# A change to a kernel

A Trainium2 kernel in raw Bass for eight cores. Each change is traced through the code before it is run; then its result is given, and at the end why.

## The inputs

From the reference program:

~~~python
D_MODEL = 1024
BATCH = 8
SEQ = 4096
DEPTH = 2
N_HEADS = 8
HEAD_DIM = 64
V_DIM = 2 * HEAD_DIM
ATTN_WIDTH = N_HEADS * 2 * HEAD_DIM
C_CONV = D_MODEL
CONV_K = 31
D_FF = 256 * ((8 * D_MODEL // 3 + 255) // 256)
Q_BLOCK = 128
EPS = 1e-6
IN_COLS = 2 * C_CONV + 3 * ATTN_WIDTH + 2 * D_MODEL
SPLIT_POINTS = [2 * C_CONV,
                2 * C_CONV + ATTN_WIDTH,
                2 * C_CONV + 2 * ATTN_WIDTH,
                2 * C_CONV + 3 * ATTN_WIDTH,
                2 * C_CONV + 3 * ATTN_WIDTH + D_MODEL]
kernel_name = "hybrid_conformer_conv_diff_attn_macaron"
def setup_inputs(seed: int = 0) -> dict:
    key = jax.random.key(seed)
    ks = jax.random.split(key, 24)
    f32 = jnp.float32
    def w(k, shape, fan_in):
        return jax.random.normal(k, shape, f32) * (fan_in ** -0.5)
    def gain(k, shape):
        return 1.0 + 0.02 * jax.random.normal(k, shape, f32)
    def bias(k, shape):
        return 0.02 * jax.random.normal(k, shape, f32)
    return {
        "x": jax.random.normal(ks[0], (BATCH, SEQ, D_MODEL), f32),
        "ffn1_norm": gain(ks[1], (DEPTH, D_MODEL)),
        "ffn1_w_in": w(ks[2], (DEPTH, D_MODEL, 2 * D_FF), D_MODEL),
        "ffn1_w_out": w(ks[3], (DEPTH, D_FF, D_MODEL), D_FF),
        "mix_norm": gain(ks[4], (DEPTH, D_MODEL)),
        "w_in": w(ks[5], (DEPTH, D_MODEL, IN_COLS), D_MODEL),
        "conv_dw": w(ks[6], (DEPTH, CONV_K, C_CONV), CONV_K),
        "conv_dw_b": bias(ks[7], (DEPTH, C_CONV)),
        "conv_ln_g": gain(ks[8], (DEPTH, C_CONV)),
        "conv_ln_b": bias(ks[9], (DEPTH, C_CONV)),
        "conv_w_out": w(ks[10], (DEPTH, C_CONV, D_MODEL), C_CONV),
        "q_norm": gain(ks[11], (DEPTH, HEAD_DIM)),
        "k_norm": gain(ks[12], (DEPTH, HEAD_DIM)),
        "lam_q": 0.1 * jax.random.normal(ks[13], (DEPTH, 2, HEAD_DIM), f32),
        "lam_k": 0.1 * jax.random.normal(ks[14], (DEPTH, 2, HEAD_DIM), f32),
        "attn_subln": gain(ks[15], (DEPTH, V_DIM)),
        "attn_w_out": w(ks[16], (DEPTH, ATTN_WIDTH, D_MODEL), ATTN_WIDTH),
        "w_out": w(ks[17], (DEPTH, D_MODEL, D_MODEL), D_MODEL),
        "ffn2_norm": gain(ks[18], (DEPTH, D_MODEL)),
        "ffn2_w_in": w(ks[19], (DEPTH, D_MODEL, 2 * D_FF), D_MODEL),
        "ffn2_w_out": w(ks[20], (DEPTH, D_FF, D_MODEL), D_FF),
    }
~~~

## The kernel

This version passes the check below. Parts that the changes do not touch are left out, as marked.

~~~python
import numpy as np
from contextlib import ExitStack
import concourse.bass as bass
import concourse.mybir as mybir
from concourse.bass_utils import run_bass_kernel_spmd
F32 = mybir.dt.float32
BF16 = mybir.dt.bfloat16
AF = mybir.ActivationFunctionType
ALU = mybir.AluOpType
D = 1024
KC = 8
DFF = 2816
MC = 22
T = 512
NH = 8
CK = 31
HALO = CK - 1
EPS = 1e-6
IN_COLS = 7168
N_CORES = 8
NSLOT = 9
SLOT_W = 2048
NPT = 6
NKV = 5
C_F1 = 0
C_MIX = 8
C_F2 = 16
C_DW = 24
C_DWB = C_DW + 8 * CK
C_LNG = C_DWB + 8
C_LNB = C_LNG + 8
C_QN = C_LNB + 8
C_KN = C_QN + 1
C_SUB = C_KN + 1
C_LQ = C_SUB + 1
C_LK = C_LQ + 128
NCV = C_LK + 128
class Buf:
    __slots__ = ("name", "w", "r")
    def __init__(self, name):
        self.name = name
        self.w = None
        self.r = {}
class DSem:
    __slots__ = ("sem", "count", "last")
    def __init__(self, sem):
        self.sem = sem
        self.count = 0
        self.last = None
class Op:
    __slots__ = ("eng", "fn", "deps", "sig", "sem", "val", "dsem", "ndma")
class Prog:
    ENGS = ("pe", "act", "dve", "pool", "sp")
    def __init__(self):
        self.ops = {e: [] for e in self.ENGS}
        self.dsems = []
    def add(self, eng, fn, reads=(), writes=(), dsem=None, ndma=1):
# ... lines 58 to 61 left out
        op.ndma = ndma
        op.sig = dsem is not None
        op.sem = None
        op.val = 0
        deps = set()
        for b in reads:
            if b.w is not None:
                deps.add(b.w)
        for b in writes:
            if b.w is not None:
                deps.add(b.w)
            for o in b.r.values():
                deps.add(o)
        if dsem is not None and dsem.last is not None:
            deps.add(dsem.last)
        if eng == "pe":
            deps = {d for d in deps if not (d.eng == "pe" and d.dsem is None)}
        op.deps = list(deps)
        for d in op.deps:
            d.sig = True
        rkey = eng if dsem is None else ("dma", id(op))
        for b in reads:
            b.r[rkey] = op
        for b in writes:
            b.w = op
            b.r = {}
        if dsem is not None:
            dsem.last = op
        self.ops[eng].append(op)
        return op
    def emit(self, nc, block, esem):
        for e in self.ENGS:
            cnt = 0
            for op in self.ops[e]:
                if op.dsem is not None:
                    op.dsem.count += 16 * op.ndma
                    op.sem = op.dsem.sem
                    op.val = op.dsem.count
                elif op.sig:
                    cnt += 1
                    op.sem = esem[e]
                    op.val = cnt
        def run(engine, e, final=None):
            known = {}
            for op in self.ops[e]:
                need = {}
                for d in op.deps:
                    k = id(d.sem)
                    if k not in need or need[k][1] < d.val:
                        need[k] = (d.sem, d.val)
                for k, (sem, val) in need.items():
                    if known.get(k, 0) < val:
                        engine.wait_ge(sem, val)
                        known[k] = val
                res = op.fn(engine)
                if op.dsem is not None:
                    if not isinstance(res, (list, tuple)):
                        res = [res]
                    assert len(res) == op.ndma
                    for ins in res:
                        ins.then_inc(op.dsem.sem, 16)
                elif op.sig:
                    res.then_inc(op.sem, 1)
            if final is not None:
                final(engine)
        def final_sp(engine):
            for ds in self.dsems:
                if ds.count > 0:
                    engine.wait_ge(ds.sem, ds.count)
        @block.tensor
        def _(eng):
            run(eng, "pe")
        @block.scalar
        def _(eng):
            run(eng, "act")
        @block.vector
        def _(eng):
            run(eng, "dve")
        @block.gpsimd
        def _(eng):
            run(eng, "pool")
        @block.sync
        def _(eng):
            run(eng, "sp", final_sp)
def chunk_table():
    out = []
    def cols(name, col, n):
        for c in range(col, col + n, 256):
            out.append((name, c, 256, 0, KC))
    def ffn(w_in, w_out):
        for g in range(MC // 2):
            cols(w_in, 256 * g, 256)
            cols(w_in, DFF + 256 * g, 256)
        for d in range(KC):
            for half in range(2):
                out.append((w_out, 128 * d, 128, 11 * half, 11))
    ffn("ffn1_w_in", "ffn1_w_out")
    ffn("ffn2_w_in", "ffn2_w_out")
    for base in (0, 1024, 2048, 3072, 5120, 6144):
        cols("w_in", base, 1024)
    for f in range(2):
        for half in range(2):
            out.append(("w_in", 4096 + 512 * f, 512, 4 * half, 4))
    for name in ("conv_w_out", "attn_w_out", "w_out"):
        cols(name, 0, D)
    return out
CHUNKS = chunk_table()
CHUNK_ID = {(c[0], c[1], c[3]): k for k, c in enumerate(CHUNKS)}
NCHUNK = len(CHUNKS)
CHUNK_W = [c[2] * c[4] for c in CHUNKS]
CHUNK_O = [sum(CHUNK_W[:k]) for k in range(NCHUNK)]
WTOT = sum(CHUNK_W)
def build_nc(S, depth, dbg=None):
    NT = S // T
    nc = bass.Bass("TRN2", target_bir_lowering=False)
    xT_in = nc.dram_tensor("xT", [D, S], F32, kind="ExternalInput").ap()
    cvec_in = nc.dram_tensor("cvec", [128, depth * NCV], F32, kind="ExternalInput").ap()
    tri_in = nc.dram_tensor("tri", [128, 512], F32, kind="ExternalInput").ap()
    w32 = nc.dram_tensor("w32", [depth, 128, WTOT], F32, kind="ExternalInput").ap()
    w16 = nc.dram_tensor("w16", [depth, 128, WTOT], BF16, kind="Internal").ap()
    yT_out = nc.dram_tensor("yT", [D, S], F32, kind="ExternalOutput").ap()
    xmid = [nc.dram_tensor(f"xmid{l}", [D, S], F32, kind="Internal").ap() for l in range(max(depth - 1, 1))]
    xs = [nc.dram_tensor(f"xs{l}", [D, S], F32, kind="Internal").ap() for l in range(depth)]
    kvs = [nc.dram_tensor(f"kvs{l}", [NH, NT, 128, 2 * T], BF16, kind="Internal").ap() for l in range(depth)]
    P = Prog()
    es = ExitStack()
    bufs = []
    def B(name):
        b = Buf(name)
        bufs.append(b)
        return b
    class Rot:
        def __init__(self, n):
            self.n = n
            self.i = 0
        def next(self):
            k = self.i % self.n
            self.i += 1
            return k
    with es:
        def sb(name, shape, dt):
            return es.enter_context(nc.sbuf_tensor(name, shape, dt))
        def mksem(name):
            return es.enter_context(nc.semaphore(name))
        def dsem(name):
            d = DSem(mksem(name))
            P.dsems.append(d)
            return d
# ... lines 210 to 219 left out
        UW = T + 32
# ... lines 221 to 237 left out
        NKN = 3
# ... lines 239 to 243 left out
        vt_ds = [dsem(f"vt_ds{i}") for i in range(3)]
        kv = [sb(f"kv{i}", [128, 2 * T], BF16) for i in range(NKV)]
        kv_b = [B(f"kv{i}") for i in range(NKV)]
        kv_ds = [dsem(f"kv_ds{i}") for i in range(NKV)]
        pt = [sb(f"pt{i}", [128, 2, T], BF16) for i in range(NPT)]
        pt_b = [B(f"pt{i}") for i in range(NPT)]
        NTMP = 6
        tmp = [sb(f"tmp{i}", [128, T], F32) for i in range(NTMP)]
        tmp_b = [B(f"tmp{i}") for i in range(NTMP)]
        NSQ = 3
        sqb = [sb(f"sqb{i}", [128, T], BF16) for i in range(NSQ)]
        sqb_b = [B(f"sqb{i}") for i in range(NSQ)]
        NTB = 3
# ... lines 257 to 287 left out
        psl = es.enter_context(nc.psum_tensor("psm", [128, T], F32))
        psm = es.enter_context(nc.psum_tensor("psl", [128, T], F32))
        pss = [es.enter_context(nc.psum_tensor(f"pss{i}", [128, 2, T], F32)) for i in range(2)]
        pso = es.enter_context(nc.psum_tensor("pso", [128, 2, T], F32))
        ps = [psl[:], psm[:], pss[0][:, 0, :], pss[0][:, 1, :], pss[1][:, 0, :], pss[1][:, 1, :], pso[:, 0, :], pso[:, 1, :]]
        ps_b = [B(f"ps{i}") for i in range(8)]
        MB = 0
        LB = 1
        OB = [6, 7]
        DENSE = [2, 3, 4, 5, 6, 7]
        cast_ds = [dsem(f"cast_ds{i}") for i in range(4)]
        wst_ds = [dsem(f"wst_ds{i}") for i in range(2)]
        def program(order):
# ... lines 301 to 321 left out
            def cvcol(l, col, n=1):
                return cv[:, l * NCV + col: l * NCV + col + n]
# ... lines 324 to 328 left out
            def cast_weights(l, ks, after=()):
                for k in ks:
                    cols = slice(CHUNK_O[k], CHUNK_O[k] + CHUNK_W[k])
                    P.add("pool", lambda e, cols=cols: e.dma_start(out=w16[l, :, cols], in_=w32[l, :, cols]),
                          reads=list(after), writes=[w16_b[l][k]], dsem=cast_ds[cast_rot.next()])
            def load_into(sl, after=()):
                if order is None or loaded[0] == len(order):
                    return
                n = loaded[0]
# ... lines 338 to 342 left out
                cols = slice(CHUNK_O[k], CHUNK_O[k] + w)
                if l == 0 and u == 0:
                    P.add("pool", lambda e: e.dma_start(out=wslot[sl][:, 0:w], in_=w32[l, :, cols]),
                          reads=list(after), writes=[wslot_b[sl]], dsem=wcast_ds[sl])
                    stored[n] = True
                else:
                    P.add("sp", lambda e: e.dma_start(out=wslot[sl][:, 0:w], in_=w16[l, :, cols]),
                          reads=[w16_b[l][k]], writes=[wslot_b[sl]], dsem=wslot_ds[sl])
                held[n] = sl
            def wnext(l, name, col, row=0):
                k = CHUNK_ID[(name, col, row)]
                n = len(asked)
                asked.append((l, k))
                nn, rows = CHUNKS[k][2], CHUNKS[k][4]
                sl = held.pop(n) if order is not None else 0
                if stored.pop(n, False):
                    w = CHUNK_W[k]
                    cols = slice(CHUNK_O[k], CHUNK_O[k] + w)
                    P.add("sp", lambda e: e.dma_start(out=w16[l, :, cols], in_=wslot[sl][:, 0:w]),
                          reads=[wslot_b[sl]], writes=[w16_b[l][k]], dsem=wst_ds[wst_rot.next()])
                return wslot[sl][:, 0:nn * rows].rearrange("p (a b) -> p a b", a=rows), wslot_b[sl], sl
            def wdone(*ws):
                for w in ws:
                    load_into(w[2])
            def mm(out, lhsT, rhs, start, stop, reads, writes):
                P.add("pe", lambda e: e.matmul(out, lhsT=lhsT, rhs=rhs, start=start, stop=stop), reads=reads, writes=writes)
            def act(out, in_, func, reads, writes, **kw):
                P.add("act", lambda e: e.activation(out=out, in_=in_, func=func, **kw), reads=reads, writes=writes)
            def stt(out, in0, scalar, in1, op0, op1, reads, writes):
                P.add("dve", lambda e: e.scalar_tensor_tensor(out=out, in0=in0, scalar=scalar, in1=in1, op0=op0, op1=op1),
                      reads=reads, writes=writes)
            def tt(out, in0, in1, op, reads, writes):
                P.add("dve", lambda e: e.tensor_tensor(out=out, in0=in0, in1=in1, op=op), reads=reads, writes=writes)
            def rstd_from_mean(ms, ms_buf):
                k = tmp_rot.next()
                act(tmp[k][:], ms, AF.Ln, [ms_buf, const_b], [tmp_b[k]], bias=epsc[:, 0:1], scale=1.0)
                act(tmp[k][:], tmp[k][:], AF.Exp, [tmp_b[k]], [tmp_b[k]], scale=-0.5)
                return k
            class Norm:
                def __init__(self, xi, bank):
                    self.xi = xi
                    self.bank = bank
                    self.pending = []
                def feed(self, c, lag=2):
                    x, x_b = xbuf[self.xi], xbuf_b[self.xi]
                    k = sq_rot.next()
                    act(sqb[k][:], x[:, c, :], AF.Square, [x_b[c]], [sqb_b[k]])
                    self.pending.append((k, c))
                    self.drain(lag)
                def drain(self, lag):
                    while len(self.pending) > lag:
                        k, c = self.pending.pop(0)
                        mm(ps[self.bank][:], ones_d[:], sqb[k][:], c == 0, c == KC - 1, [sqb_b[k], const_b], [ps_b[self.bank]])
                def steps(self, l, gcol, hi):
                    self.drain(0)
                    x, x_b = xbuf[self.xi], xbuf_b[self.xi]
                    kr = rstd_from_mean(ps[self.bank][:], ps_b[self.bank])
                    for c in range(KC):
                        stt(hbuf[hi][:, c, :], x[:, c, :], cvcol(l, gcol + c), tmp[kr][:], ALU.mult, ALU.mult,
                            [x_b[c], tmp_b[kr], cv_b], [hbuf_b[hi][c]])
                        yield
                def finish(self, l, gcol, hi):
                    run(self.steps(l, gcol, hi))
            is_open = [False]
            def chain(bank, lhs, rhs, n, reads, wbuf):
                for c in range(n):
                    mm(ps[bank][:], lhs(c), rhs(c), c == 0, c == n - 1, [wbuf, reads[c]], [ps_b[bank]])
                    is_open[0] = c < n - 1
                    if c < n - 1:
                        yield
            def run(gen):
                for _ in gen:
                    pass
            def ffn_gen(l, which, hi, xi, bank, tanh, post=None, hook=None, middle=None):
                h, h_b = hbuf[hi], hbuf_b[hi]
                x, x_b = xbuf[xi], xbuf_b[xi]
                for g in range(MC // 2):
                    wa = wnext(l, which + "_w_in", 256 * g)
                    wb = wnext(l, which + "_w_in", DFF + 256 * g)
                    for mi in range(2):
# ... lines 423 to 425 left out
                        yield from chain(ba, lambda c: wa[0][:, c, cs], lambda c: h[:, c, :], KC, h_b, wa[1])
                        k = tmp_rot.next()
                        if tanh:
                            act(tmp[k][:], ps[ba][:], AF.Tanh, [ps_b[ba]], [tmp_b[k]], scale=0.5)
                            stt(tmp[k][:], tmp[k][:], 1.0, ps[ba][:], ALU.add, ALU.mult, [tmp_b[k], ps_b[ba]], [tmp_b[k]])
                        else:
                            act(tmp[k][:], ps[ba][:], AF.Silu, [ps_b[ba]], [tmp_b[k]])
                        yield
# ... lines 434 to 436 left out
                        if mi == 1:
                            wdone(wa, wb)
                        if hook is not None:
                            hook(m)
                        yield
                if middle is not None:
                    yield from middle()
                for d in range(KC):
                    w2 = [wnext(l, which + "_w_out", 128 * d, 11 * half) for half in range(2)]
                    bk = bank()
                    for m in range(MC):
                        wd = w2[m // 11]
                        mm(ps[bk][:], wd[0][:, m % 11, :], hid[:, m, :], m == 0, m == MC - 1, [wd[1], hid_b[m]], [ps_b[bk]])
                        is_open[0] = m < MC - 1
                        if m < MC - 1:
                            yield
                    wdone(*w2)
                    stt(x[:, d, :], ps[bk][:], 0.25 if tanh else 0.5, x[:, d, :], ALU.mult, ALU.add,
                        [ps_b[bk], x_b[d]], [x_b[d]])
                    if post is not None:
                        post(d)
                    yield
            def dense_bank():
                return DENSE[dense_rot.next()]
            seq = [(l, i) for l in range(depth) for i in range(NT)]
            def x_move(n, c, b, ext, to_ext, bufs_c):
                v = ext.rearrange("(c p) t -> p c t", p=128)[:, c, seq[n][1] * T:(seq[n][1] + 1) * T]
                s_ = xbuf[b][:, c, :]
                P.add("sp", lambda e: e.dma_start(out=v if to_ext else s_, in_=s_ if to_ext else v),
                      reads=[xbuf_b[b][c]] if to_ext else bufs_c, writes=bufs_c if to_ext else [xbuf_b[b][c]], dsem=x_ds[b][c])
            def x_load(n, c):
                l, i = seq[n]
                x_move(n, c, 0, xT_in if l == 0 else xmid[l - 1], False, [xm_b[l - 1][i][c]] if l > 0 else [])
            def x_spill(n, c):
                l, i = seq[n]
                x_move(n, c, 0, xs[l], True, [xs_b[l][i][c]])
            def x_back(n, c):
                l, i = seq[n]
                x_move(n, c, 1, xs[l], False, [xs_b[l][i][c]])
            def x_store(n, c):
                l, i = seq[n]
                x_move(n, c, 1, yT_out if l == depth - 1 else xmid[l], True, [xm_b[l][i][c]])
            def layer_setup(l):
                lam_init = 0.8 - 0.6 * float(np.exp(-0.3 * l))
                P.add("dve", lambda e: e.tensor_single_scalar(out=lay[:, l * 8 + 0:l * 8 + 1], in_=cvcol(l, C_QN), scalar=0.125, op=ALU.mult),
                      reads=[cv_b], writes=[lay_b])
                P.add("dve", lambda e: e.tensor_single_scalar(out=lay[:, l * 8 + 1:l * 8 + 2], in_=cvcol(l, C_SUB), scalar=1.0 - lam_init, op=ALU.mult),
                      reads=[cv_b], writes=[lay_b])
                tt(lamt[:], cvcol(l, C_LQ, 128), cvcol(l, C_LK, 128), ALU.mult, [cv_b], [lamt_b])
                P.add("dve", lambda e: e.reduce_sum(out=lam2[:, 0:2], in_=lamt[:].rearrange("p (a b) -> p a b", a=2),
                                                    axis=mybir.AxisListType.X),
                      reads=[lamt_b], writes=[lam2_b])
                act(lam2[:, 2:4], lam2[:, 0:2], AF.Exp, [lam2_b], [lam2_b])
                stt(lay[:, l * 8 + 2:l * 8 + 3], lam2[:, 3:4], -lam_init, lam2[:, 2:3], ALU.add, ALU.subtract, [lam2_b], [lay_b])
            def conv_gen(l):
                for c0 in range(0, KC, 2):
                    for k in range(CK):
                        for c in (c0, c0 + 1):
                            if k == 0:
                                P.add("dve", lambda e, c=c: e.tensor_scalar(out=y_all[:, c, :], in0=u_all[:, c, 0:T],
                                                                           scalar1=cvcol(l, C_DW + c * CK), scalar2=cvcol(l, C_DWB + c),
                                                                           op0=ALU.mult, op1=ALU.add),
                                      reads=[u_b[c], cv_b], writes=[y_b[c]])
                            else:
                                stt(y_all[:, c, :], u_all[:, c, k:k + T], cvcol(l, C_DW + c * CK + k), y_all[:, c, :],
                                    ALU.mult, ALU.add, [u_b[c], y_b[c], cv_b], [y_b[c]])
                            yield
                    for c in (c0, c0 + 1):
                        act(uh[:, c, :], u_all[:, c, T:T + HALO], AF.Copy, [u_b[c]], [uh_b[c]])
            def conv_ln(l):
                pend = []
                def stats():
                    c, k1, k2 = pend.pop(0)
                    mm(ps[MB][:], ones_d[:], tmpb[k1][:], c == 0, c == KC - 1, [tmpb_b[k1], const_b], [ps_b[MB]])
                    mm(ps[LB][:], ones_d[:], tmpb[k2][:], c == 0, c == KC - 1, [tmpb_b[k2], const_b], [ps_b[LB]])
                for c in range(KC):
                    k1 = tmpb_rot.next()
                    k2 = tmpb_rot.next()
                    act(tmpb[k1][:], y_all[:, c, :], AF.Copy, [y_b[c]], [tmpb_b[k1]])
                    act(tmpb[k2][:], y_all[:, c, :], AF.Square, [y_b[c]], [tmpb_b[k2]])
                    pend.append((c, k1, k2))
                    yield
                    stats()
                kvar = tmp_rot.next()
                act(rl[0], ps[MB][:], AF.Copy, [ps_b[MB]], [rl_b[0]])
                tt(tmp[kvar][:], rl[0], rl[0], ALU.mult, [rl_b[0]], [tmp_b[kvar]])
# ... lines 523 to 529 left out
                for c in range(KC):
# ... lines 531 to 534 left out
                    yield
            def project(n, pump, first=None):
                l, i = seq[n]
                h, h_b = hbuf[n % 2], hbuf_b[n % 2]
                if i == 0:
                    P.add("dve", lambda e: e.memset(u_all[:, :, 0:HALO], 0.0), writes=u_b)
                else:
                    for cc in range(KC):
                        act(u_all[:, cc, 0:HALO], uh[:, cc, :], AF.Copy, [uh_b[cc]], [u_b[cc]])
                for cp in range(KC // 2):
                    wg = wnext(l, "w_in", 1024 + 256 * cp)
                    wa = wnext(l, "w_in", 256 * cp)
                    for ci in range(2):
# ... lines 548 to 551 left out
                        run(chain(ba, lambda c: wa[0][:, c, cs], lambda c: h[:, c, :], KC, h_b, wa[1]))
                        k = tmp_rot.next()
                        act(tmp[k][:], ps[bg][:], AF.Tanh, [ps_b[bg]], [tmp_b[k]], scale=0.5)
                        stt(u_all[:, cc, HALO:HALO + T], tmp[k][:], 1.0, ps[ba][:], ALU.add, ALU.mult,
                            [tmp_b[k], ps_b[ba]], [u_b[cc]])
                        if cc == 0 and first is not None:
                            first()
                        if cp > 0:
                            pump(3.5)
                    wdone(wg, wa)
                pending = []
                def heads(which):
                    base = 3072 if which == "k" else 2048
                    for jp in range(NH // 2):
                        w = wnext(l, "w_in", base + 256 * jp)
                        for ji in range(2):
                            j = 2 * jp + ji
                            bk = dense_bank()
                            run(chain(bk, lambda c: w[0][:, c, 128 * ji:128 * (ji + 1)], lambda c: h[:, c, :], KC, h_b, w[1]))
                            ksq = tmpb_rot.next()
                            act(tmpb[ksq][:], ps[bk][:], AF.Square, [ps_b[bk]], [tmpb_b[ksq]])
                            pending.append((which, j, bk, ksq))
                            if len(pending) > 1:
                                head_tail(*pending.pop(0))
                            pump(2.0)
                        wdone(w)
                def head_tail(which, j, bk, ksq):
                    b2 = LB if j % 2 else MB
                    mm(ps[b2][:], ones_q[:], tmpb[ksq][:], True, True, [tmpb_b[ksq], const_b], [ps_b[b2]])
                    kr = rstd_from_mean(ps[b2][:], ps_b[b2])
                    if which == "k":
                        r = kn_rot.next()
                        stt(kn[r][:], ps[bk][:], cvcol(l, C_KN), tmp[kr][:], ALU.mult, ALU.mult,
                            [ps_b[bk], tmp_b[kr], cv_b], [kn_b[r]])
                        P.add("sp", lambda e: e.dma_start(out=kvs[l][j, i, :, 0:T], in_=kn[r][:]),
                              reads=[kn_b[r]], writes=[kv_db[l][j][i]], dsem=kn_ds[r])
                    else:
                        stt(qT[:, j, :], ps[bk][:], lay[:, l * 8:l * 8 + 1], tmp[kr][:], ALU.mult, ALU.mult,
                            [ps_b[bk], tmp_b[kr], lay_b], [qT_b[j]])
                heads("k")
                for f in range(2):
                    w2 = [wnext(l, "w_in", 4096 + 512 * f, 4 * half) for half in range(2)]
                    for tc in range(T // 128):
                        bk = dense_bank()
                        for c in range(KC):
                            w = w2[c // 4]
                            mm(ps[bk][:], h[:, c, 128 * tc:128 * (tc + 1)], w[0][:, c % 4, :], c == 0, c == KC - 1,
                               [h_b[c], w[1]], [ps_b[bk]])
                        if pending:
                            head_tail(*pending.pop(0))
                        r = vt_rot.next()
                        act(vt[r][:], ps[bk][:], AF.Copy, [ps_b[bk]], [vt_b[r]])
                        dst = kvs[l][4 * f:4 * f + 4, i, :, T + 128 * tc:T + 128 * (tc + 1)].rearrange("h p e -> p h e")
                        P.add("sp", lambda e, r=r, dst=dst: e.dma_start(out=dst, in_=vt[r][:].rearrange("p (h e) -> p h e", h=4)),
                              reads=[vt_b[r]], writes=[kv_db[l][j][i] for j in range(4 * f, 4 * f + 4)], dsem=vt_ds[r])
                        pump(1.8)
                    wdone(*w2)
                heads("q")
                while pending:
                    head_tail(*pending.pop(0))
            def attention(n, fill, pump, oc_eng, slots, reserve):
                l, i = seq[n]
                nkb = 4 * (i + 1)
                nsteps = NH * nkb
                kvq = [(j, t) for j in range(NH) for t in range(i + 1)]
                kv_at = {}
                kv_n = [0]
                nsl = len(slots)
                def kv_load():
                    if kv_n[0] == len(kvq):
                        return
                    q = kv_n[0]
                    j, t = kvq[q]
                    s = q % NKV
                    P.add("sp", lambda e: e.dma_start(out=kv[s][:], in_=kvs[l][j, t]),
                          reads=[kv_db[l][j][t]], writes=[kv_b[s]], dsem=kv_ds[s])
                    kv_at[(j, t)] = s
                    kv_n[0] += 1
                for _ in range(NKV):
                    kv_load()
                def span(kb):
                    r = kb - 4 * i
                    return r, (128 * r if r > 0 else 0)
                half = [slice(0, 64), slice(64, 128)]
                uses = [0]
                def slot():
                    w = slots[uses[0] % nsl]
                    uses[0] += 1
                    return pss[w], [ps_b[2 + 2 * w], ps_b[3 + 2 * w]]
                def scores(g):
                    if g >= nsteps:
                        return
                    j, kb = divmod(g, nkb)
                    s = kv_at[(j, kb // 4)]
                    r, c0 = span(kb)
                    ks = slice(128 * (kb % 4), 128 * (kb % 4 + 1))
                    S_, S_b = slot()
                    for c in range(2):
                        mm(S_[:, c, c0:T], kv[s][half[c], ks], qT[half[c], j, c0:T], True, r < 0,
                           [kv_b[s], qT_b[j]], [S_b[c]])
                    if r >= 0:
                        for hh in range(2):
                            for c in range(2):
                                mm(S_[:, c, c0:c0 + 128], tri[half[c], 256 + 128 * hh:384 + 128 * hh],
                                   tri[half[c], 128 * hh:128 * (hh + 1)], False, hh == 1, [tri_b], [S_b[c]])
                    p_ = g % NPT
                    act(pt[p_][:, :, c0:T], S_[:, :, c0:T], AF.Exp, S_b, [pt_b[p_]])
                def values(g):
                    j, kb = divmod(g, nkb)
                    s = kv_at[(j, kb // 4)]
                    r, c0 = span(kb)
                    vs_ = slice(T + 128 * (kb % 4), T + 128 * (kb % 4 + 1))
                    p_ = g % NPT
                    for c in range(2):
                        mm(ps[OB[c]][:, c0:T], kv[s][:, vs_], pt[p_][:, c, c0:T], kb == 0, kb == nkb - 1,
                           [kv_b[s], pt_b[p_]], [ps_b[OB[c]]])
                NG = 4 if i > 0 else 2
                RG = 32 * NG
                def sums(g):
                    for gg in range(g - 3, g + 1):
                        j, kb = divmod(gg, nkb)
                        r, c0 = span(kb)
                        p_ = gg % NPT
                        for c in range(2):
                            m = 2 * kb + c
                            q = m % NG
                            mm(ps[LB][32 * q:32 * q + 32, c0:T], ones_1[:], pt[p_][:, c, c0:T], m < NG, m >= 2 * nkb - NG,
                               [const_b, pt_b[p_]], [ps_b[LB]])
                def unload():
                    o_b = [ps_b[b] for b in OB]
                    if oc_eng == "act":
                        act(oc2[:], pso[:], AF.Copy, o_b, oc_b)
                        P.add("dve", lambda e: e.tensor_copy(out=lhi[0:RG, :], in_=ps[LB][0:RG, :]), reads=[ps_b[LB]], writes=[lhi_b])
                    else:
                        P.add("dve", lambda e: e.tensor_copy(out=oc2[:], in_=pso[:]), reads=o_b, writes=oc_b)
                        act(lhi[0:RG, :], ps[LB][0:RG, :], AF.Copy, [ps_b[LB]], [lhi_b])
                    tt(llo[0:RG, :], ps[LB][0:RG, :], lhi[0:RG, :], ALU.subtract, [ps_b[LB], lhi_b], [llo_b])
                def settle(j):
                    last = j > 0
                    S_, S_b = slot()
                    for c in range(2):
                        mm(S_[:, c, :], sel[0:RG, c, :], lhi[0:RG, :], True, False, [const_b, lhi_b], [S_b[c]])
                        mm(S_[:, c, :], sel[0:RG, c, :], llo[0:RG, :], False, True, [const_b, llo_b], [S_b[c]])
                    if last:
                        mm(ps[LB][:], ones_h[:], osq[:], True, True, [osq_b, const_b], [ps_b[LB]])
                    act(rl2[:], S_[:], AF.Ln, S_b, rl_b)
                    kr = tmp_rot.next()
                    if last:
                        act(tmp[kr][:], ps[LB][:], AF.Ln, [ps_b[LB], const_b], [tmp_b[kr]], bias=epsc[:, 0:1], scale=1.0)
                    yield
                    if last:
                        act(tmp[kr][:], tmp[kr][:], AF.Exp, [tmp_b[kr]], [tmp_b[kr]], scale=-0.5)
                        emit_head(j - 1, kr)
                    act(rl2[:], rl2[:], AF.Exp, rl_b, rl_b, scale=-1.0)
                    tt(oc2[:], oc2[:], rl2[:], ALU.mult, oc_b + rl_b, oc_b)
                    ko = j % 2
                    stt(ob[ko][:], oc[1], lay[:, l * 8 + 2:l * 8 + 3], oc[0], ALU.mult, ALU.add,
                        [oc_b[0], oc_b[1], lay_b], [ob_b[ko]])
                    yield
                    act(osq[:], ob[ko][:], AF.Square, [ob_b[ko]], [osq_b])
                def emit_head(j, kr):
                    stt(qT[:, j, :], ob[j % 2][:], lay[:, l * 8 + 1:l * 8 + 2], tmp[kr][:], ALU.mult, ALU.mult,
                        [ob_b[j % 2], tmp_b[kr], lay_b], [qT_b[j]])
                def rest():
                    yield from settle(NH - 1)
                    yield
                    mm(ps[LB][:], ones_h[:], osq[:], True, True, [osq_b, const_b], [ps_b[LB]])
                    kr = rstd_from_mean(ps[LB][:], ps_b[LB])
                    emit_head(NH - 1, kr)
                late = None
                if nsl > 1:
                    scores(0)
                    scores(1)
                for g in range(nsteps):
                    j, kb = divmod(g, nkb)
                    head = j > 0
                    if nsl == 1:
                        scores(g)
                        if head and kb == 0:
                            fill.chains(1)
                        else:
                            fill.step(g, nsteps)
                    elif not (head and kb == 1):
                        scores(g + 2)
                    if late is not None:
                        late = None if next(late, "done") == "done" else late
                    if nsl > 1 and head and kb == 0:
                        fill.chains(1)
                    if head and kb == 1:
                        late = settle(j - 1)
                        next(late)
                        if nsl > 1:
                            scores(g + 2)
                    values(g)
                    if head and kb == 1:
                        fill.chains(1)
                    if kb % 4 == 3:
                        sums(g)
                        if nsl == 1 or g + 2 < nsteps:
                            kv_load()
                    if nsl > 1 and not (head and kb < 2):
                        fill.step(g, nsteps)
                    pump(1.0 + fill.taken() * 0.22)
                    if kb == nkb - 1:
                        if late is not None:
                            run(late)
                            late = None
                        unload()
                return rest()
            def merge(n, first, half_way, post):
                l, i = seq[n]
                h, h_b = hbuf[n % 2], hbuf_b[n % 2]
                x, x_b = xbuf[1], xbuf_b[1]
                m1 = [oc[0], oc[1], rl[0], rl[1]]
                m1_b = [oc_b[0], oc_b[1], rl_b[0], rl_b[1]]
                for f in range(2):
                    for part in range(2):
                        gcol = (6144, 5120)[part]
                        wname = ("attn_w_out", "conv_w_out")[part]
                        src, src_b = ((qT, qT_b), (cT, u_b))[part]
                        for dp in range(2):
                            wg = wnext(l, "w_in", gcol + 512 * f + 256 * dp)
                            wo = wnext(l, wname, 512 * f + 256 * dp)
                            for di in range(2):
                                dd = 2 * dp + di
                                d = 4 * f + dd
                                cs = slice(128 * di, 128 * (di + 1))
                                bg, bo = dense_bank(), dense_bank()
                                run(chain(bg, lambda c: wg[0][:, c, cs], lambda c: h[:, c, :], KC, h_b, wg[1]))
                                k = tmp_rot.next()
                                act(tmp[k][:], ps[bg][:], AF.Tanh, [ps_b[bg]], [tmp_b[k]], scale=0.5)
                                run(chain(bo, lambda c: wo[0][:, c, cs], lambda c: src[:, c, :], KC, src_b, wo[1]))
                                if part == 0:
                                    stt(m1[dd][:], tmp[k][:], 1.0, ps[bo][:], ALU.add, ALU.mult, [tmp_b[k], ps_b[bo]], [m1_b[dd]])
                                else:
                                    stt(tmp[k][:], tmp[k][:], 1.0, ps[bo][:], ALU.add, ALU.mult, [tmp_b[k], ps_b[bo]], [tmp_b[k]])
                                    tt(mg[:, d, :], tmp[k][:], m1[dd][:], ALU.add, [tmp_b[k], m1_b[dd]], [mg_b[d]])
                                if d == 0 and part == 0:
                                    first()
                            wdone(wg, wo)
                    if f == 0:
                        half_way()
                for dp in range(KC // 2):
                    wo = wnext(l, "w_out", 256 * dp)
                    for di in range(2):
                        d = 2 * dp + di
                        bk = dense_bank()
                        run(chain(bk, lambda c: wo[0][:, c, 128 * di:128 * (di + 1)], lambda c: mg[:, c, :], KC, mg_b, wo[1]))
                        stt(x[:, d, :], ps[bk][:], 0.5, x[:, d, :], ALU.mult, ALU.add, [ps_b[bk], x_b[d]], [x_b[d]])
                        post(d)
                    wdone(wo)
            class Fill:
                def __init__(self, gen, left, keep, burst):
                    self.gen = gen
                    self.left = left
                    self.keep = keep
                    self.burst = burst
                    self.credit = 0.0
                    self.count = 0
                def one(self):
                    if self.gen is None:
                        return False
                    if next(self.gen, "done") == "done":
                        self.gen = None
                        return False
                    self.left = max(0, self.left - 1)
                    self.count += 1
                    return True
                def taken(self):
                    k = self.count
                    self.count = 0
                    return k
                def chains(self, k):
                    while is_open[0] and self.one():
                        pass
                    for _ in range(k):
                        if self.one():
                            while is_open[0] and self.one():
                                pass
                def step(self, g, nsteps):
                    self.credit += max(0, self.left - self.keep) / (nsteps - g)
                    if self.credit < self.burst:
                        return
                    while self.credit >= 1 and self.one():
                        self.credit -= 1
                        if self.burst > 1 and not is_open[0]:
                            return
                def flush(self):
                    while self.one():
                        pass
            def norm1_gen(n, bank):
                nn = Norm(0, bank)
                for c in range(KC):
                    nn.feed(c, 2)
                    is_open[0] = True
                    yield
                nn.drain(0)
                is_open[0] = False
                yield from nn.steps(seq[n][0], C_F1, n % 2)
            def fill_gen(n, bank):
                more = n + 2 < len(seq)
                if n < 0:
                    yield from norm1_gen(n + 2, bank())
                else:
                    yield from ffn_gen(seq[n][0], "ffn2", n % 2, 1, bank, True, lambda d: x_store(n, d), None,
                                       (lambda: norm1_gen(n + 2, bank())) if more else None)
            NFFN = MC * 2 * KC + KC * MC
            n0 = Norm(0, LB)
            for c in range(KC):
# ... lines 861 to 868 left out
            def first_ffn(n, hook, busy):
                nm = Norm(0, LB)
                wait = []
                def post(d):
                    x_spill(n, d)
                    wait.append(d)
                    if busy():
                        hook(d + MC)
                    else:
                        while wait:
                            nm.feed(wait.pop(0))
# ... lines 880 to 884 left out
            for n, (l, i) in enumerate(seq):
                nxt = n + 1 < len(seq)
                if i == 0 and l > 0:
                    layer_setup(l)
                cg = conv_gen(l)
                due = [0.0]
                conv_on = [True]
                def pump(us):
                    due[0] += us * 1.25
                    while conv_on[0] and due[0] >= 1.0:
                        due[0] -= 1.0
                        if next(cg, "done") == "done":
                            conv_on[0] = False
                if n == 0:
                    for c in range(KC):
                        if nxt:
                            x_load(1, c)
                project(n, pump, None if n == 0 else (lambda: nh.finish(seq[n - 1][0], C_F2, (n - 1) % 2)))
                if l + 1 < depth and i >= min(2, NT - 1):
                    per = -(-NCHUNK // max(1, NT - 2))
                    for _ in range(min(per, len(casts))):
                        cl, k = casts.pop(0)
                        cast_weights(cl, [k], [qT_b[NH - 1]])
                small = n > 0 and i <= 1
                banks = [0, 4, 5] if small else [0]
                m_rot = Rot(len(banks))
                more = n > 0 or nxt
                fill = Fill(fill_gen(n - 1, lambda: banks[m_rot.next()]) if more else None,
                            (NFFN if n > 0 else 0) + (17 if nxt else 0), 64 if n > 0 else 0,
                            1 if small or n == 0 else 4)
                rest = attention(n, fill, pump, "act" if i < 3 else "dve", [0] if small else [0, 1], None)
                fill.chains(2)
                next(rest)
                fill.flush()
                if nxt:
                    ln = conv_ln(l)
                    ln_on = [True]
                    def hook(m):
                        if m < 3:
                            next(rest, None)
                        if 3 <= m < 3 + KC:
                            x_back(n, m - 3)
                        if m == 3:
                            run(rest)
                        if conv_on[0]:
                            pump(2.5)
                        elif m > 3 and ln_on[0]:
                            ln_on[0] = next(ln, "done") != "done"
                    nm, wait = first_ffn(n + 1, hook, lambda: ln_on[0])
                    pump(1000.0)
                    run(ln)
                    for d in wait:
                        nm.feed(d)
                    def half_way():
                        if n + 2 < len(seq):
                            for c in range(KC):
                                x_load(n + 2, c)
                    nh = Norm(1, LB)
                    merge(n, lambda: nm.finish(seq[n + 1][0], C_MIX, (n + 1) % 2), half_way, lambda d: nh.feed(d))
                else:
                    for c in range(KC):
                        x_back(n, c)
                    run(rest)
                    pump(1000.0)
                    run(conv_ln(l))
                    nh = Norm(1, LB)
# ... lines 951 to 963 left out
        program(asked)
        if dbg is not None:
            dbg["sbuf_remaining"] = nc.sbuf_bytes_remaining
            dbg["nops"] = {e: len(P.ops[e]) for e in Prog.ENGS}
# ... lines 968 to 970 left out
def make_cvec(inp, depth):
    cv = np.zeros((128, depth * NCV), np.float32)
    for l in range(depth):
        o = l * NCV
        def pc(v):
            return np.ascontiguousarray(np.asarray(v, np.float32).reshape(KC, 128).T)
# ... lines 977 to 985 left out
        cv[:, o + C_QN] = np.tile(np.asarray(inp["q_norm"][l], np.float32), 2)
        cv[:, o + C_KN] = np.tile(np.asarray(inp["k_norm"][l], np.float32), 2)
# ... lines 988 to 991 left out
def make_tri():
    k = np.arange(128)[:, None]
    q = np.arange(128)[None, :]
    neg = np.where(q < k, -30000.0, 0.0).astype(np.float32)
    eye = np.eye(128, dtype=np.float32)
    half = np.concatenate([neg[0:64], neg[64:128], eye[0:64], eye[64:128]], axis=1)
    return np.concatenate([half, half], axis=0)
def pack_weights(inp, depth):
    w = np.empty((depth, 128, WTOT), np.float32)
    for k, (name, col, n, row, rows) in enumerate(CHUNKS):
        v = np.asarray(inp[name], np.float32)[:depth, 128 * row:128 * (row + rows), col:col + n]
        v = v.reshape(depth, rows, 128, n).transpose(0, 2, 1, 3).reshape(depth, 128, rows * n)
        w[:, :, CHUNK_O[k]:CHUNK_O[k] + rows * n] = v
    return w
_NC_CACHE = {}
def run(inputs, S, depth, n_cores, trace=False):
    key = (S, depth)
    if key not in _NC_CACHE:
        _NC_CACHE[key] = build_nc(S, depth)
    nc = _NC_CACHE[key]
    x = np.asarray(inputs["x"], np.float32)
    cvec = make_cvec(inputs, depth)
    tri = make_tri()
    w32 = pack_weights(inputs, depth)
    in_maps = []
    for b in range(n_cores):
        in_maps.append({"xT": np.ascontiguousarray(x[b, :S].T), "cvec": cvec, "tri": tri, "w32": w32})
    res = run_bass_kernel_spmd(nc, in_maps, core_ids=list(range(n_cores)), trace=trace)
    out = np.stack([np.ascontiguousarray(r["yT"].T) for r in res.results], axis=0)
    return out.astype(np.float32), res
def kernel(**inputs):
    out, _ = run(inputs, 4096, 2, N_CORES)
    return out
~~~

## The check

Each version is built for the chip and then run in the instruction-level simulator with its race detector on. The run must end, and the outputs must be finite and agree with the reference within bounds. A version can fail by a data race, a semaphore race, a deadlock, NaN or inf, wrong values, a read of memory that it has not written, or a refusal by the build. The simulator fills memory that was never written with NaN and refuses most reads of bytes that still belong to an earlier tile.

## Change 1, to the kernel above

~~~diff
--- before.py
+++ after.py
@@ -662,9 +662,11 @@
                     r, c0 = span(kb)
                     vs_ = slice(T + 128 * (kb % 4), T + 128 * (kb % 4 + 1))
                     p_ = g % NPT
-                    for c in range(2):
-                        mm(ps[OB[c]][:, c0:T], kv[s][:, vs_], pt[p_][:, c, c0:T], kb == 0, kb == nkb - 1,
-                           [kv_b[s], pt_b[p_]], [ps_b[OB[c]]])
+                    for turn in range(2):
+                        for hh in range(2):
+                            c = (turn + hh) % 2
+                            mm(ps[OB[c]][:, c0:T], kv[s][half[hh], vs_], pt[p_][half[hh], c, c0:T], kb == 0 and turn == 0,
+                               kb == nkb - 1 and turn == 1, [kv_b[s], pt_b[p_]], [ps_b[OB[c]]])
                 NG = 4 if i > 0 else 2
                 RG = 32 * NG
                 def sums(g):
~~~

### Trace

1. The diff has one hunk, in `values(g)`. Two matmuls with a 128-partition contraction become four with 64 partitions. They touch PSUM banks `OB = [6, 7]`, `kv[s]` partitions 0-63 or 64-127, `pt[p_]` the same halves, the start/stop flags and the issue order. Tile counts and semaphore declarations stay the same.

2. Unrolling `c = (turn + hh) % 2` gives:
 - M1: turn 0, hh 0, c 0: rows 0-63, bank 6.
 - M2: turn 0, hh 1, c 1: rows 64-127, bank 7.
 - M3: turn 1, hh 0, c 1: rows 0-63, bank 7.
 - M4: turn 1, hh 1, c 0: rows 64-127, bank 6.

3. Are the sums complete? Bank 6 receives lower half from M1 and upper half from M4, both with `pt[p_][..., 0, ...]`. Bank 7 receives upper from M2 and lower from M3, both with c = 1. Each product is taken once, so the arithmetic equals the former K=128 product.

4. Are the flags right? At kb = 0, M1 starts bank 6 and M2 starts bank 7; M3 and M4 have start false and add. At a middle kb all four add. At kb = nkb - 1 only M3 and M4 stop. For i = 0, kb = 3, c0 = 384, so columns 384-511 are added to; kb = 0 has c0 = 0 and covered all 512 columns. The output covers 128 partitions, so a start clears one whole bank and never the other. In issue order no partial sum is lost.

5. Operands: `half[hh]` is applied to both `kv[s]` and `pt[p_]`, so both sides begin at partition 0 or 64. The stationary part is [64, 128], the moving part [64, T - c0], at most 512 columns. `scores` already uses 64-partition operands at those starts. `pt` columns c0:T were written by Exp on all partitions before this use. These operands are legal and initialised.

6. Cross-engine waits: reads of `kv_b[s]` and `pt_b[p_]` are listed on all four, and `ps_b[OB[c]]` is written by all. `unload` depends on the last writer of each bank: M3 for bank 7 and M4 for bank 6. For bank 7, M2 precedes M3 in program order, and the Trainium skill's TensorE page gives matmul completion in program order. Of the four, M4 is the latest PE reader of `kv_b` and `pt_b`. Release of the slots is therefore sound.

7. What orders M2 against M3 on bank 7? `add` computes a dependency through `b.w`, and then `if eng == "pe": deps = {d for d in deps if not (d.eng == "pe" and d.dsem is None)}` removes it. No `wait_ge` stands between them; only the PE queue does.

8. Is queue order enough here? M2 occupies row groups 64-127 and M3 rows 0-63, so they are different row tiles of one tiling mode. The Trainium skill's PSUM page states that different row tiles may not access the same bank at once, that software must synchronise them, and that the hardware raises `PSUM_COLLISION` at four or more columns. The smallest width here is 128. In-order start and completion does not prevent overlap: matmuls of distinct row groups run concurrently, a few ns apart in start.

9. Timeline with 512 columns: M1 and M2 stream side by side into banks 6 and 7. M3 needs M1's rows and may follow it closely, while M2's tail is still writing bank 7. M4 likewise may enter bank 6 on rows 64-127 beside M3, after M1's tail. The `turn` rotation separates banks within each pair, but nothing enforces the boundary between pairs. The pair M2/M3 is adjacent in the queue with no full-array matmul between.

10. Compare `scores`: `half[c]` always goes with `S_[:, c, ...]`, and the mask matmuls use `tri[half[c], ...]` into the same c. `make_tri` stacks `half` twice, so each row tile can add both halves of the mask to its own bank. There a bank never changes row tile inside a group. In `settle` with RG = 64, rows 0-63 write both banks of a slot, but earlier score writes were read by ACT's Exp, and the slot's `S_b` supplies that wait. The new code has no such reader between M2 and M3.

11. Remaining neighbours: `sums` uses all 128 rows into bank 1 and takes every row group. DENSE chains are also K=128. Neither adds another fault. No new wait is introduced, so no cycle appears. Parts of `add` and `emit` are marked as possibly incomplete, yet the dependency filter and wait loop are printed.

12. Weighing: values, flags, operands and waits to other engines hold. The finding is two unsynchronised TensorE writes from different row tiles into bank 7 (M2, M3), and the same for bank 6 (M1, M4), met in the first `values(0)`. The forecast is a PSUM bank conflict reported as a data race; the remaining doubt is whether the check resolves PE writes down to row tiles.

Verdict before the run: it fails with a data race (chance of passing: 18 in 100).

### Result

The version failed with a data race.

~~~text
PsumBankConflict: PSUM bank conflict (core 0): PE WRITE(pso) and the earlier PE WRITE(pso) both use PSUM bank 7, partitions 0-31, and nothing orders them: the earlier instruction is PE instruction #900 and engine PE is only synchronized with PE instructions through #886. PSUM collision: two Tensor Engine matmuls from different row tiles (stationary operands at SBUF partitions 64 and 0, tiling mode 64x128) write the same PSUM bank quadrant (partitions 0-127 and 0-127) without ordering. The PE array runs different row tiles of one tiling mode concurrently; on trn2 this is NRT error 1004 (PSUM_COLLISION) at 4 or more fp32 columns per matmul and silently wrong sums at 1-2 columns.
Prior Instruction I-1130 :  PE Matmult out=[dt.float32@pso_set+512:[[1024, 128], [1, 512]]] in=[dt.bfloat16@pt0_set+66048:[[1024, 64], [1, 512]], dt.bfloat16@kv0_set+66048:[[1024, 64], [1, 128]]] start_tensor_calc=True stop_tensor_calc=False tile_size=(64, 128) tile_position=(64, 0) 
Current Instruction I-1131 :  PE Matmult out=[dt.float32@pso_set+512:[[1024, 128], [1, 512]]] in=[dt.bfloat16@pt0_set+512:[[1024, 64], [1, 512]], dt.bfloat16@kv0_set+512:[[1024, 64], [1, 128]]] start_tensor_calc=False stop_tensor_calc=False tile_size=(64, 128) tile_position=(0, 0) 
~~~

## Trying a fix

Steps 7 to 9 found it. #900 (I-1130, stationary at partition 64) is M2, and I-1131 (stationary at partition 0) is M3, in bank 7. A repair must make the PE wait for the bank's previous writer at each row-tile change, the boundary to the next `values` included.

~~~diff
--- before.py
+++ after.py
@@ -666,6 +666,10 @@
                         for hh in range(2):
                             c = (turn + hh) % 2
+                            prev = ps_b[OB[c]].w
                             mm(ps[OB[c]][:, c0:T], kv[s][half[hh], vs_], pt[p_][half[hh], c, c0:T], kb == 0 and turn == 0,
                                kb == nkb - 1 and turn == 1, [kv_b[s], pt_b[p_]], [ps_b[OB[c]]])
+                            if kb > 0 or turn > 0:
+                                prev.sig = True
+                                P.ops["pe"][-1].deps.append(prev)
                 NG = 4 if i > 0 else 2
                 RG = 32 * NG
~~~

M3 now waits for M2's completion count, which includes M1's, and the next step's M1 waits for M4. At `kb == 0`, turn 0, the unload's readers already order the bank. Each pair stays free to overlap. The PE waits only on its own earlier increments, so no cycle arises. The risks are a larger PE semaphore count, with a ceiling that is not printed, and state reset in left-out lines. Both look small beside the closed conflict. Chance of passing: 88 in 100.

The patched version passed the check.

The run confirms that the waits close the conflict; it was not on a chip. The patch cures the fault: each row-tile change in a bank waits. It keeps the four half-row matmuls and gives up overlap between pairs. "the unload's readers already order the bank" holds for `j > 0` only; at `j == 0` the readers of the earlier dense work do. The risk over left-out reset lines did not show.

## Why change 1 failed

The rule that decides the case stands in the message and on the PSUM page of the Trainium skill: different row tiles of one tiling mode must not write one bank quadrant unsynchronised, and queue order does not synchronise them. Before the change each matmul in `values` had K=128 and used all rows, so a bank met no change of row tile there and the edge that `add` strips was not needed.

A chip would be harmed too: that page gives measured error 1004 at four or more fp32 columns, and the narrowest write here has 128. This kernel was not run on a chip.

The trace in hindsight. The forecast was right. Steps 7 and 8 decided it, and both hold. One remark in step 11 is false: only `add` has lines marked as left out, while `emit` is printed whole; the argument does not depend on it. Step 9's "after M1's tail" is a timing guess that sits loosely beside step 12's claim of a bank 6 conflict; the message names only bank 7, so bank 6 stays likely, not shown. The patched version orders that pair as well. Step 9 looks at the boundary between pairs inside one `values`; the same change of row tile comes between one `values` and the next of a head, and the patched version waits there too. The doubt in step 12, whether the check resolves PE writes down to row tiles, is settled by the message.

To carry over. When a full-K matmul accumulating into a PSUM bank is split into partition halves, check whether any two writers of one quadrant of that bank use different row tiles of one tiling mode, across loop steps too; PE queue order does not order them, and where a dependency filter drops PE-on-PE edges, only an explicit drain or a wait that comes from elsewhere, such as one for another engine's read of the bank between the two writes, does.
